# A change to a kernel

A Trainium2 kernel in raw Bass. Each change is traced through the code before it is run; then its result is given, and at the end why.

## The inputs

From the reference program:

~~~python
D_MODEL = 1024
BATCH = 1
SEQ = 256
DEPTH = 1
HEAD_DIM = 64
A_HEADS = 8
B_HEADS = 8
N_SELF_HEADS = A_HEADS + B_HEADS
W_A = A_HEADS * HEAD_DIM
W_B = B_HEADS * HEAD_DIM
MOBA_BLOCK = 256
MOBA_TOPK = 3
MOBA_Q_CHUNK = 64
Q_BLOCK = 128
DSA_KV_RANK = 256
IDX_HEADS = 8
IDX_DIM = 32
DSA_TOPK = 256
REL_BUCKETS = 32
REL_MAX_DIST = 128
X_HEADS = 4
W_X = X_HEADS * HEAD_DIM
MEM_LEN = 256
N_GROUPS = 4
EXPERTS_PER_GROUP = 8
N_EXPERTS = N_GROUPS * EXPERTS_PER_GROUP
EXPERT_TOPK = 2
D_EXPERT = 512
MOE_BLOCK = 256
EPS = 1e-6
NEG = -1e30
OFF_AQ = 0
OFF_AK = OFF_AQ + W_A
OFF_AV = OFF_AK + W_A
OFF_BQ = OFF_AV + W_A
OFF_CKV = OFF_BQ + W_B
OFF_IQ = OFF_CKV + DSA_KV_RANK
OFF_IK = OFF_IQ + IDX_HEADS * IDX_DIM
OFF_IW = OFF_IK + IDX_DIM
OFF_GA = OFF_IW + IDX_HEADS
OFF_GB = OFF_GA + D_MODEL
IN_COLS = OFF_GB + D_MODEL
kernel_name = 'hybrid_moba_dsa_hmoe_block'
_drawn_inputs = setup_inputs
def setup_inputs(seed: int = 0) -> dict:
    key = jax.random.key(seed)
    ks = jax.random.split(key, 26)
    def nrm(k, shape, scale):
        return jax.random.normal(k, shape, jnp.float32) * scale
    def gain(k, shape):
        return 1.0 + 0.02 * jax.random.normal(k, shape, jnp.float32)
    L = DEPTH
    return {
        'x': nrm(ks[0], (BATCH, SEQ, D_MODEL), 1.0),
        'mem': nrm(ks[1], (BATCH, MEM_LEN, D_MODEL), 1.0),
        'rel_bias': nrm(ks[2], (REL_BUCKETS, N_SELF_HEADS), 0.5),
        'final_norm': gain(ks[3], (D_MODEL,)),
        'norm_mix': gain(ks[4], (L, D_MODEL)),
        'w_in': nrm(ks[5], (L, D_MODEL, IN_COLS), D_MODEL ** -0.5),
        'ckv_norm': gain(ks[6], (L, DSA_KV_RANK)),
        'w_uk': nrm(ks[7], (L, DSA_KV_RANK, W_B), DSA_KV_RANK ** -0.5),
        'w_uv': nrm(ks[8], (L, DSA_KV_RANK, W_B), DSA_KV_RANK ** -0.5),
        'w_oa': nrm(ks[9], (L, W_A, D_MODEL), W_A ** -0.5),
        'w_ob': nrm(ks[10], (L, W_B, D_MODEL), W_B ** -0.5),
        'w_out': nrm(ks[11], (L, D_MODEL, D_MODEL), D_MODEL ** -0.5),
        'norm_x': gain(ks[12], (L, D_MODEL)),
        'mem_norm': gain(ks[13], (L, D_MODEL)),
        'wq_x': nrm(ks[14], (L, D_MODEL, W_X), D_MODEL ** -0.5),
        'wk_x': nrm(ks[15], (L, D_MODEL, W_X), D_MODEL ** -0.5),
        'wv_x': nrm(ks[16], (L, D_MODEL, W_X), D_MODEL ** -0.5),
        'wo_x': nrm(ks[17], (L, W_X, D_MODEL), W_X ** -0.5),
        'norm_moe': gain(ks[18], (L, D_MODEL)),
        'w_group': nrm(ks[19], (L, D_MODEL, N_GROUPS), D_MODEL ** -0.5),
        'b_group': nrm(ks[20], (L, N_GROUPS), 0.01),
        'w_router': nrm(ks[21], (L, D_MODEL, N_EXPERTS), D_MODEL ** -0.5),
        'b_router': nrm(ks[22], (L, N_EXPERTS), 0.01),
        'w1': nrm(ks[23], (L, N_EXPERTS, D_MODEL, D_EXPERT), D_MODEL ** -0.5),
        'w3': nrm(ks[24], (L, N_EXPERTS, D_MODEL, D_EXPERT), D_MODEL ** -0.5),
        'w2': nrm(ks[25], (L, N_EXPERTS, D_EXPERT, D_MODEL), D_EXPERT ** -0.5),
    }
def setup_inputs(seed=0):
    import zlib
    import numpy as np
    out = dict(_drawn_inputs(seed))
    spreads = {}
    factors = {'final_norm': 9.034,
     'ckv_norm': 4.828,
     'norm_x': 4.887,
     'mem_norm': 4.769,
     'b_group': 33.496,
     'b_router': 43.473,
     'norm_moe': 8.0}
    for name, (base, spread) in spreads.items():
        noise = np.random.default_rng([zlib.crc32(name.encode()), seed]).standard_normal(out[name].shape)
        drawn = base * np.exp(spread * noise) if base else spread * noise
        out[name] = jnp.asarray(drawn.astype(out[name].dtype))
    for name, factor in factors.items():
        out[name] = (out[name] * factor).astype(out[name].dtype)
    return out
~~~

## The kernel

This version passes the check below. Parts that the changes do not touch are left out, as marked.

~~~python
import math
from contextlib import ExitStack
import numpy as np
import concourse.bass as bass
from concourse import mybir
ALU = mybir.AluOpType
ACT = mybir.ActivationFunctionType
AX_X = mybir.AxisListType.X
F32 = mybir.dt.float32
F32R = mybir.dt.float32r
I32 = mybir.dt.int32
P = 128
T, D = 256, 1024
TT = T // P
KD = D // P
HEADS, HD = 8, 64
W_HEADS = HEADS * HD
RANK = 256
IDX_HEADS, IDX_DIM = 8, 32
TOPK = min(256, T // 4)
BUCKETS, MAX_DIST = 32, 128
MEM, X_HEADS = 256, 4
W_X = X_HEADS * HD
GROUPS, PER_GROUP = 4, 8
EXPERTS = GROUPS * PER_GROUP
D_E = 512
FC = D_E // P
N_RT = GROUPS + EXPERTS
EPS = 1e-6
NEG = -1e30
TAKEN = -3e38
SCALE = HD ** -0.5
C_AQ, C_AK, C_AV, C_BQ = (i * W_HEADS for i in range(4))
C_CKV = 4 * W_HEADS
C_IQ = C_CKV + RANK
C_IK = C_IQ + IDX_HEADS * IDX_DIM
C_GA = C_IK + IDX_DIM + IDX_HEADS
C_GB = C_GA + D
SLOTS = 32
SHARE = P // SLOTS
STEPS = EXPERTS // SHARE
ROUNDS = T // SLOTS
RING = 3
MOE_SLOTS = [6, 7, 1, 2, 3, 4, 5, 8, 0]
MOE_RING = len(MOE_SLOTS)
SLOT = 4096
MOE_CHUNKS = 12
UNROLL = 2
TURNS = STEPS // UNROLL
TURN_CHUNKS = UNROLL * MOE_CHUNKS
K_ID, K_LT, K_ONE, K_CAUSAL = 0, P, 2 * P, 3 * P
K_SLOT = K_CAUSAL + 3 * P
K_N = K_SLOT + SLOTS
def shape_constants():
    c = np.zeros((P, K_N), np.float32)
    p = np.arange(P)[:, None]
    i = np.arange(P)[None, :]
    c[:, K_ID:K_ID + P] = p == i
    c[:, K_LT:K_LT + P] = p < i
    c[:, K_ONE:K_ONE + P] = 1.0
    c[:, K_CAUSAL:K_CAUSAL + P] = np.where(i > p, NEG, 0.0)
    c[:, K_CAUSAL + P:K_CAUSAL + 3 * P] = np.where(np.arange(T)[None, :] > p + P, NEG, 0.0)
    c[:, K_SLOT:K_SLOT + SLOTS] = 1 + np.arange(SLOTS)
    dist = T - 1 - np.arange(T + P)
    exact = BUCKETS // 2
    b = np.zeros((BUCKETS, T + P), np.float32)
    for m, n in enumerate(dist):
        if n < 0:
            continue
        if n >= exact:
            n = min(exact + int(math.log(n / exact) / math.log(MAX_DIST / exact) * (BUCKETS - exact)), BUCKETS - 1)
        b[n, m] = 1.0
    below = np.broadcast_to(np.where(dist < 0, NEG, 0.0).astype(np.float32), (2 * HEADS, T + P))
    return c, b, np.ascontiguousarray(below)
JOBS = (["iq", "ikw", "ckv", "ckvT", "aq0", "aq1", "ak0", "ak1", "av0", "av1", "km", "vm"]
        + [f"ga{i}" for i in range(4)]
        + ["kb0", "kb1", "vb0", "vb1", "bq0", "bq1", "gb0", "gb1", "gb2", "oa0", "gb3", "oa1", "oa2", "oa3"]
        + [f"ob{i}" for i in range(4)]
        + [f"out{i}" for i in range(4)] + ["qx", "ox0", "ox1"] + [f"xo{i}" for i in range(4)])
CHUNKS = ["ckv_iq", "aq", "ak", "av", "kx_vx", "ga0", "ga1", "uk_uv", "bq", "gb0", "gb1",
          "oa", "ob", "out0", "out1", "qx_ox"]
LAST_JOB = {"ckv_iq": "ckv", "aq": "aq1", "ak": "ak1", "av": "av1", "kx_vx": "vm", "ga0": "ga1", "ga1": "ga3",
            "uk_uv": "vb1", "bq": "bq1", "gb0": "gb1", "gb1": "gb3", "oa": "oa3", "ob": "ob3", "out0": "out1",
            "out1": "out3", "qx_ox": "xo3"}
PARTS = {"uk_uv": 2, "kx_vx": 2, "qx_ox": 2}
assert (len(CHUNKS) - 1) % RING == MOE_SLOTS[-1]
SPLITS = (["iq", "ikw", "ckv", "aq0", "aq1", "ak0", "ak1", "av0", "av1", "km", "vm"] + [f"ga{i}" for i in range(4)]
          + ["bq0", "bq1", "gb0", "gb1", "gb2", "oa0", "gb3", "oa1", "oa2", "oa3"]
          + [f"ob{i}" for i in range(4)] + [f"out{i}" for i in range(4)] + ["qx"])
SLOT_JOBS = [[], ["km", "vm"], ["ga0", "ga1"], ["ga2", "ga3"], ["bq0", "bq1"], ["gb0", "gb1"], ["gb2", "oa0"],
             ["gb3", "oa1"], ["oa2", "oa3"]]
POOL_LOW = ("oa0", "oa1", "oa3", "ob1", "ob3", "out1")
IKW = 4 * IDX_DIM + IDX_HEADS
def low_parts(name):
    by_pool = name in POOL_LOW
    return by_pool, sum((n in POOL_LOW) == by_pool for n in SPLITS[:SPLITS.index(name) + 1])
def landed(name):
    c = CHUNKS.index(name)
    return c % RING, 16 * sum(PARTS.get(CHUNKS[i], 1) for i in range(c % RING, c + 1, RING))
def moe_unit(q):
    j = q % MOE_CHUNKS
    if j < 8:
        return j // 2 % 2, 2 * (j // 4) + j % 2
    return 2, j - 8
def unit_of(matrix, e):
    return 4 * (e // 2) + 2 * matrix + e % 2 if matrix < 2 else 8 + e
def moe_slot(q):
    return MOE_SLOTS[q % MOE_RING]
def moe_landed(q):
    s = moe_slot(q)
    same = [i for i in range(TURN_CHUNKS) if moe_slot(i) == s]
    own = sum(PARTS.get(CHUNKS[i], 1) for i in range(s, len(CHUNKS), RING)) if s < RING else 0
    return 16 * (own + sum(i <= q for i in same)), 16 * len(same)
def used_before(q):
    last = [i for i in range(-TURN_CHUNKS, q) if moe_slot(i % TURN_CHUNKS) == moe_slot(q)][-1]
    return last + 1
def decoder_layer(nc, x, mem, rel_bias, final_norm, norm_mix, w_in, ckv_norm, w_uk, w_uv, w_oa, w_ob,
                  w_out, norm_x, mem_norm, wq_x, wk_x, wv_x, wo_x, norm_moe, w_group, b_group,
                  w_router, b_router, w1, w3, w2, consts, buckets, below, out):
    with ExitStack() as ctx:
        def sb(name, shape, dt=F32):
            return ctx.enter_context(nc.sbuf_tensor(name, shape, dt))
        def sem(name):
            return ctx.enter_context(nc.semaphore(name))
        slots_own = sb("slots_own", [P, RING, SLOT])
        with ExitStack() as early:
            def sb_early(name, shape):
                return early.enter_context(nc.sbuf_tensor(name, shape, F32R))
            o_parts = sb_early("o_parts", [P, 4, 4, T])
            w_high = sb_early("w_high", [P, 2, 2048])
            w_low = sb_early("w_low", [P, 2, 2048])
        oA, oB = (o_parts[:, 0], o_parts[:, 1]), (o_parts[:, 2], o_parts[:, 3])
        tT_high, tT_low = (o_parts[:, i:i + 2].rearrange("p a b t -> p (a b) t") for i in (0, 2))
        slots_late = sb("slots_late", [P, 3, SLOT])
        attn_data = sb("attn_data", [P, 2, SLOT])
        x_sb = sb("x_sb", [P, TT, D])
        xn = sb("xn", [P, TT, D])
        with ExitStack() as early:
            h_high, h_low = (early.enter_context(nc.sbuf_tensor(f"h_{p}", [P, KD, T], F32R)) for p in ("high", "low"))
        slot_last = sb("slot_last", [P, SLOT])
        ring = ([slots_own[:, i, :] for i in range(RING)] + [slots_late[:, i, :] for i in range(3)]
                + [attn_data[:, i, :] for i in range(2)] + [slot_last[:]])
        ga = sb("ga", [P, KD, T])
        gb = sb("gb", [P, KD, T])
        bias = attn_data[:, 0, :].rearrange("p (h c) -> p h c", h=2 * HEADS)
        aqT, akT, kbT = (attn_data[:, 1, i * 1024:(i + 1) * 1024].rearrange("p (a b) -> p a b", a=4) for i in range(3))
        av = attn_data[:, 1, 3072:4096].rearrange("p (a b) -> p a b", a=TT)
        bqT = sb("bqT", [P, 4, T])
        vb = sb("vb", [P, TT, W_HEADS])
        iqT = sb("iqT", [P, 2, T])
        ikT = sb("ikT", [P, T])
        iw = sb("iw", [P, TT, IDX_HEADS])
        ckvn = sb("ckvn", [P, TT, RANK])
        memory_kv_data = sb("memory_kv_data", [P, D])
        kmT = memory_kv_data[:, 0:512].rearrange("p (a b) -> p a b", a=2)
        vm = memory_kv_data[:, 512:1024].rearrange("p (a b) -> p a b", a=2)
        score = sb("score", [P, 3 * P])
        logit = xn[:].rearrange("p a b -> p (a b)")[:, 0:12 * P].rearrange("p (i h c) -> p i h c", i=2, h=2)
        probT = sb("probT", [P, 2, 2, 3 * P])
        const = sb("const", [P, K_N])
        w_ikw = sb("w_ikw", [P, KD, IDX_DIM + IDX_HEADS])
        w_rt = sb("w_rt", [P, KD, GROUPS + EXPERTS])
        b_rt = sb("b_rt", [P, GROUPS + EXPERTS])
        gain = sb("gain", [P, 5, KD])
        qscale = sb("qscale", [P, TT])
        gain_c = sb("gain_c", [P, 2])
        rel_sb = sb("rel_sb", [BUCKETS, 2 * HEADS])
        half = sb("half", [P, 2])
        ssq = sb("ssq", [P, 6, 2])
        var = sb("var", [P, 6, 2])
        rstd = sb("rstd", [P, 6, 2])
        top8 = sb("top8", [P, 2, 8])
        nmax = sb("nmax", [P, 8, 4])
        esum = sb("esum", [P, 8, 4])
        erec = sb("erec", [P, 8, 4])
        xnmax = sb("xnmax", [P, X_HEADS, 2])
        xsum = sb("xsum", [P, X_HEADS, 2])
        xrec = sb("xrec", [P, X_HEADS, 2])
        rs = sb("rs", [P, 4, TT])
        rl = sb("rl", [P, TT, GROUPS + EXPERTS])
        wanted = sb("wanted", [P, TT, 2, 8])
        most = sb("most", [P, 1])
        most_i = sb("most_i", [P, 1], I32)
        mem_sb = ga[:].rearrange("p a b -> p (a b)").rearrange("p (t d) -> p t d", t=TT)
        junk = gb
        relu = xn
        relu4 = relu[:].rearrange("p a b -> p (a b)")[:, 0:4 * 3 * P].rearrange("p (h c) -> p h c", h=4)
        bias_rows = probT[0:2 * HEADS, 0, 0, :]
        one_hot = probT[0:BUCKETS, 1, 0, :]
        below_sb = probT[0:2 * HEADS, 1, 1, :]
        ckvT = iqT
        qxT = iqT
        unpicked = score
        oxT = ckvn
        def flat(buf):
            return buf.rearrange("p a b -> p (a b)")
        xprob = flat(ga[:]).rearrange("p (h t m) -> p h t m", h=X_HEADS, t=TT)
        xprobT = flat(gb[:]).rearrange("p (h m t) -> p h m t", h=X_HEADS, m=2)
        rt = flat(gb[:])[:, 0:14 * TT * EXPERTS].rearrange(
            "p (n t e) -> p n t e", n=14, t=TT)
        fgain = memory_kv_data[:]
        xT = ga
        rlT = probT[0:N_RT, 0, 0, 0:T]
        xeT = flat(ga[:, 0:4]).rearrange("p (k s) -> p k s", k=KD)
        y_sb = flat(ga[:, 4:8])
        silu_sb = flat(bqT[:])[:, 0:D_E]
        act_sb = flat(bqT[:])[:, D_E:2 * D_E]
        actT = flat(vb[:])[:, 0:D_E].rearrange("p (f s) -> p f s", f=FC)
        selwT = flat(vb[:])[:, D_E:D_E + T]
        sel = iqT[:, 0].rearrange("p (t e s) -> p t e s", t=TT, e=SHARE)
        selw = iqT[:, 1].rearrange("p (t e s) -> p t e s", t=TT, e=SHARE)
        ident = const[:, K_ID:K_ID + P]
        ps = ctx.enter_context(nc.psum_tensor("ps", [P, 8, 512], F32))
        turned = ps[:, 2:6, :].rearrange("p b (k t) -> p (b k) t", k=2)
        bias_dram = nc.dram_tensor("bias_rows_dram", [2 * HEADS, T + P], F32).ap()
        bias_rep = nc.dram_tensor("bias_rep_dram", [2 * HEADS, P, T + P], F32).ap()
        mem_in, ident_in, const_in, gain_in = sem("mem_in"), sem("ident_in"), sem("const_in"), sem("gain_in")
        iq_in = sem("iq_in")
        x_in = [sem(f"x_in{t}") for t in range(TT)]
        gain0_in = sem("gain0_in")
        small_in, tab_in, bias_out, bias_repeated, bias_in, fgain_in = (
            sem("small_in"), sem("tab_in"), sem("bias_out"), sem("bias_repeated"), sem("bias_in"), sem("fgain_in"))
        slot_in = [sem(f"slot_in{i}") for i in range(MOE_RING)]
        chunk_used = sem("chunk_used")
        half_set = sem("half_set")
        squares = [sem(f"squares{t}") for t in range(TT)]
        rstd_set = [sem(f"rstd_set{t}") for t in range(TT)]
        xn_set = [sem(f"xn_set{t}") for t in range(TT)]
        mem_scaled = [sem(f"mem_scaled{t}") for t in range(TT)]
        turn_done = sem("turn_done")
        h_high_set, h_low_set = sem("h_high_set"), sem("h_low_set")
        split_high = sem("split_high")
        low_set = (sem("low_set_v"), sem("low_set_p"))
        o_split, merge_added, merge_high = sem("o_split"), sem("merge_added"), sem("merge_high")
        biasrow_done, biasrow_set = sem("biasrow_done"), sem("biasrow_set")
        proj_done = [sem(f"proj_done{i}") for i in range(2)]
        proj_free = [sem(f"proj_free{i}") for i in range(2)]
        idx_done, relu_set, idx_added = sem("idx_done"), sem("relu_set"), sem("idx_added")
        csq_done, crstd_set = sem("csq_done"), sem("crstd_set")
        s_done, s_read, max_set, exp_set, prob_set = (
            sem("s_done"), sem("s_read"), sem("max_set"), sem("exp_set"), sem("prob_set"))
        probT_done, probT_copied_a, probT_copied_v = (
            sem("probT_done"), sem("probT_copied_a"), sem("probT_copied_v"))
        o_done, o_copied = sem("o_done"), sem("o_copied")
        gates_set = sem("gates_set")
        merged_set = sem("merged_set")
        resid_set = sem("resid_set")
        xs_done, xmax_set, xexp_set, xprob_set = (
            sem("xs_done"), sem("xmax_set"), sem("xexp_set"), sem("xprob_set"))
        xpT_done, xpT_copied_a, xpT_copied_v = sem("xpT_done"), sem("xpT_copied_a"), sem("xpT_copied_v")
        xresid_set = sem("xresid_set")
        router_set, xturned, xT_copied = sem("router_set"), sem("xturned"), sem("xT_copied")
        logitsT_done, logitsT_copied, logits_done, count_done, count_read, qscale_set = (
            sem("logitsT_done"), sem("logitsT_copied"), sem("logits_done"), sem("count_done"), sem("count_read"),
            sem("qscale_set"))
        rexp_asked, rexp_set = sem("rexp_asked"), sem("rexp_set")
        routed, most_set = sem("routed"), sem("most_set")
        sel_set, xe_done, xe_copied, selwT_done, selwT_copied = (
            sem("sel_set"), sem("xe_done"), sem("xe_copied"), sem("selwT_done"), sem("selwT_copied"))
        silu_set, act_set, actT_done, actT_copied = (
            sem("silu_set"), sem("act_set"), sem("actT_done"), sem("actT_copied"))
        y_left_done, y_copied_a, y_copied_v, added = (
            sem("y_left_done"), sem("y_copied_a"), sem("y_copied_v"), sem("added"))
        moe_done, fsq, frstd_set, gained, out_written = (
            sem("moe_done"), sem("fsq"), sem("frstd_set"), sem("gained"), sem("out_written"))
        out_set = [sem(f"out_set{t}") for t in range(TT)]
        dve_step, pool_step = sem("dve_step"), sem("pool_step")
        sel_made, moved = sem("sel_made"), sem("moved")
        ikw_in = sem("ikw_in")
        chunk_asked = sem("chunk_asked")
        def job(name):
            j = JOBS.index(name)
            return j % 2, j // 2 + 1
        def job_computed(eng, name):
            b, n = job(name)
            eng.wait_ge(proj_done[b], n)
            return ps[:, b, :]
        def job_evacuated(eng, name):
            b, n = job(name)
            eng.wait_ge(proj_free[b], n)
        def evacuates(ins, name):
            ins.then_inc(proj_free[job(name)[0]], 1)
        def chunk(name):
            return ring[CHUNKS.index(name) % RING]
        def w512(name):
            return chunk(name).rearrange("p (k n) -> p k n", k=KD)
        def halves(name):
            return chunk(name).rearrange("p (a k n) -> p a k n", a=2, k=KD)
        def weights(name):
            if name in ("iq", "ckv"):
                return "ckv_iq", halves("ckv_iq")[:, ("iq", "ckv").index(name)]
            if name in ("km", "vm"):
                return "kx_vx", halves("kx_vx")[:, ("km", "vm").index(name)]
            if name == "qx":
                return "qx_ox", halves("qx_ox")[:, 0]
            stem, i = name[:-1], int(name[-1])
            if stem in ("oa", "ob"):
                return stem, chunk(stem).rearrange("p (k n) -> p k n", k=4)[:, :, 256 * i:256 * i + 256]
            c = f"{stem}{i // 2}" if stem in ("ga", "gb", "out") else stem
            return c, w512(c)[:, :, 256 * (i % 2):256 * (i % 2) + 256]
        def part(buf, name):
            k, n = (KD, IKW) if name == "ikw" else weights(name)[1].shape[1:]
            return buf[:, SPLITS.index(name) % 2, 0:k * n].rearrange("p (k n) -> p k n", k=k)
        def pieces(name, buf):
            dst = part(buf, name)
            if name != "ikw":
                return [(weights(name)[1], dst)]
            keys = w_ikw[:, :, 0:IDX_DIM].unsqueeze(2).to_broadcast([P, KD, 4, IDX_DIM])
            return [(keys, dst[:, :, 0:4 * IDX_DIM].rearrange("p k (j d) -> p k j d", j=4)),
                    (w_ikw[:, :, IDX_DIM:], dst[:, :, 4 * IDX_DIM:])]
        def chunk_landed(eng, name):
            s, v = landed(name)
            eng.wait_ge(slot_in[s], v)
        def weights_landed(eng, name):
            if name == "ikw":
                eng.wait_ge(ikw_in, 16)
            elif name == "iq":
                eng.wait_ge(iq_in, 16)
            else:
                chunk_landed(eng, weights(name)[0])
        def weights_split(eng, name):
            by_pool, n = low_parts(name)
            eng.wait_ge(low_set[by_pool], n)
        def low_weights(eng, name):
            eng.wait_ge(split_high, SPLITS.index(name) + 1)
            for (src, low), (_, high) in zip(pieces(name, w_low), pieces(name, w_high)):
                m = eng.tensor_tensor(low, src, high.bitcast(F32), ALU.subtract)
            m.then_inc(low_set[low_parts(name)[0]], 1)
# ... lines 329 to 332 left out
            def cols(c0, n):
                return w_in2.rearrange("(p k) n -> p k n", k=KD)[:, :, c0:c0 + n]
            def chunk_done(name):
                if name in SPLITS:
                    weights_split(sp, SPLITS[SPLITS.index(name) - 1])
                    weights_split(sp, name)
                else:
                    job_computed(sp, name)
            def fill(name, parts):
                c = CHUNKS.index(name)
                if c >= RING:
                    chunk_done(LAST_JOB[CHUNKS[c - RING]])
                at = 0
                for src in parts:
                    n = src.shape[1] * src.shape[2]
                    dst = chunk(name)[:, at:at + n].rearrange("p (k n) -> p k n", n=src.shape[2])
                    sp.dma_start(dst, src).then_inc(slot_in[c % RING], 16)
                    at += n
# ... lines 351 to 400 left out
            def load(q, e0):
                matrix, e = moe_unit(q)
                src = expert_weights[matrix][:, bass.ds(e0 + (q // MOE_CHUNKS) * SHARE + e, 1), :]
                s = moe_slot(q)
                sp.dma_start(ring[s].unsqueeze(1), src).then_inc(slot_in[s], 16)
            def load_part(turn, expert, first, end):
                used = [sp.snap(turn * TURN_CHUNKS + used_before(q)) for q in range(first, end)]
                e0 = sp.snap(expert)
                for q in range(first, end):
                    sp.wait_ge(chunk_used, used[q - first])
                    sp.sem_inc(chunk_asked, 1)
                    load(q, e0)
            def load_rest(r, first_part_loaded):
                per_turn = UNROLL * SHARE
                if not first_part_loaded:
                    load_part(r * TURNS, 0, 0, MOE_RING)
                with sp.Fori(0, TURNS - 1) as g:
                    load_part(r * TURNS + g, g * per_turn, MOE_RING, TURN_CHUNKS)
                    load_part(r * TURNS + g + 1, g * per_turn + per_turn, 0, MOE_RING)
                load_part(r * TURNS + (TURNS - 1), (TURNS - 1) * per_turn, MOE_RING, TURN_CHUNKS)
# ... lines 421 to 448 left out
            def turn(src, ready):
                for t in range(TT):
                    pe.wait_ge(ready[t], 1)
                    for b in range(4):
                        for k in range(2 * b, 2 * b + 2):
                            m = pe.transpose(turned[:, k, t * P:(t + 1) * P], src[:, t, k * P:(k + 1) * P], ident)
                        if t == TT - 1:
                            m.then_inc(turn_done, 1)
            def turn_residual(b):
                pe.wait_ge(resid_set, b + 1)
                for k in range(2 * b, 2 * b + 2):
                    for t in range(TT):
                        m = pe.transpose(turned[:, k, t * P:(t + 1) * P], x_sb[:, t, k * P:(k + 1) * P], ident)
                m.then_inc(turn_done, 1)
            h = (h_high, h_low)
            def h_ready(n):
                def ready(k):
                    if k % 2 == 0:
                        pe.wait_ge(h_low_set, 4 * n + k // 2 + 1)
                return ready
            def begin(name):
                b, n = job(name)
                if n > 1:
                    pe.wait_ge(proj_free[b], n - 1)
                return ps[:, b, :]
            def end(ins, name):
                ins.then_inc(proj_done[job(name)[0]], 1)
            def columns(name, w, src, blocks, width):
                o = begin(name)
                kk = w.shape[1]
                for i, c in enumerate(blocks):
                    for k in range(kk):
                        m = pe.matmul(o[:, i * width:(i + 1) * width], w[:, k, c * P:(c + 1) * P], src[:, k, :],
                                      start=(k == 0), stop=(k == kk - 1))
                end(m, name)
                return m
            def rows(name, w, src, tiles, c0, n):
                o = begin(name)
                kk = w.shape[1]
                for i, t in enumerate(tiles):
                    for k in range(kk):
                        m = pe.matmul(o[:, i * n:(i + 1) * n], src[:, k, t * P:(t + 1) * P], w[:, k, c0:c0 + n],
                                      start=(k == 0), stop=(k == kk - 1))
                end(m, name)
                return m
# ... lines 494 to 507 left out
            def split_rows(name, src, ready=None):
                o = begin(name)
                weights_split(pe, name)
                wh, wl = part(w_high, name), part(w_low, name)
                for t in range(TT):
                    for k in range(KD):
                        if ready and t == 0:
                            ready(k)
                        for j, (w, x_) in enumerate(((wh, src[0]), (wl, src[0]), (wh, src[1]))):
                            m = pe.matmul(o[:, t * 256:(t + 1) * 256], x_[:, k, t * P:(t + 1) * P], w[:, k, :],
                                          start=(k + j == 0), stop=(k == KD - 1 and j == 2))
                end(m, name)
# ... lines 520 to 548 left out
            def index_logits(b):
                for h in range(4):
                    q = 32 * h
                    pe.matmul(ps[:, 2 + h, 0:P], iqT[q:q + 32, b, 0:P], ikT[q:q + 32, 0:P], start=True, stop=True)
                    m = pe.matmul(ps[:, 2 + h, P:3 * P], iqT[q:q + 32, b, P:T], ikT[q:q + 32, :],
                                  start=True, stop=True)
                m.then_inc(idx_done, 1)
# ... lines 556 to 591 left out
            def turn_probs(n):
                pe.wait_ge(prob_set, n + 1)
                if n >= 1:
                    pe.wait_ge(o_split, n)
                for h in range(2):
                    if n >= 1:
                        pe.wait_ge((probT_copied_a, probT_copied_v)[h], n)
                    for c in range(3):
                        m = pe.transpose(ps[:, 6 + h, c * P:(c + 1) * P], logit[:, n % 2, h, c * P:(c + 1) * P], ident)
                    m.then_inc(probT_done, 1)
# ... lines 602 to 620 left out
            def latent():
                job_evacuated(pe, "ckvT")
                chunk_landed(pe, "uk_uv")
                w = chunk("uk_uv")[:, 0:2048].rearrange("p (a k n) -> p a k n", a=2, k=2)
                columns("kb0", w[:, 0], ckvT, (0, 1), T)
                columns("kb1", w[:, 0], ckvT, (2, 3), T)
                rows("vb0", w[:, 1], ckvT, (0,), 0, 512)
                rows("vb1", w[:, 1], ckvT, (1,), 0, 512)
# ... lines 629 to 647 left out
            def merged_ready(k):
                if k % 2 == 0:
                    pe.wait_ge(merged_set, k // 2 + 1)
# ... lines 651 to 686 left out
            def turn_for_router(i):
                pe.wait_ge(xresid_set, i + 1)
                for j in range(4):
                    k = 4 * (i % 2) + j
                    m = pe.transpose(ps[:, 2 + i, j * P:(j + 1) * P], x_sb[:, i // 2, k * P:(k + 1) * P], ident)
                m.then_inc(xturned, 1)
            def route(t):
                for k in range(KD):
                    if k % 4 == 0:
                        pe.wait_ge(xT_copied, 2 * t + k // 4 + 1)
                    m = pe.matmul(ps[0:N_RT, 6 + t, 0:P], w_rt[:, k, :], xT[:, k, t * P:(t + 1) * P],
                                  start=(k == 0), stop=(k == KD - 1))
                m.then_inc(logitsT_done, 1)
# ... lines 700 to 718 left out
            def start_sum(t):
                for c in range(2):
                    pe.matmul(ps[:, 2 * t + c, :], ident, x_sb[:, t, 512 * c:512 * c + 512],
                              start=True, stop=True, skip_group_check=True)
# ... lines 723 to 742 left out
                def unit(matrix, e):
                    q = u * MOE_CHUNKS + unit_of(matrix, e)
                    value, per_turn = moe_landed(q)
                    pe.wait_ge(slot_in[moe_slot(q)], turn * per_turn + value)
                    return ring[moe_slot(q)].rearrange("p (k n) -> p k n", k=KD if matrix < 2 else FC)
# ... lines 748 to 801 left out
            def round_of_steps(r):
                with pe.Fori(0, TURNS) as g:
                    for u in range(UNROLL):
                        expert_step(g + r * TURNS, u)
# ... lines 806 to 814 left out
        def _(act):
            def square(src, n, t, junk, signal):
                return act.activation(junk, src, ACT.Square, accum_out=ssq[:, n, t:t + 1]).then_inc(signal, 1)
            def scaled(src, n, t):
                return act.activation(xn[:, t, :].rearrange("p (k q) -> p k q", k=KD),
                                      src.rearrange("p (q k) -> p k q", k=KD), ACT.Copy, scale=rstd[:, n, t:t + 1])
            def split_turned(n, b, g, high):
                act.wait_ge(turn_done, 4 * n + b + 1)
                for k in range(2 * b, 2 * b + 2):
                    m = act.activation(high[:, k, :], turned[:, k, :], ACT.Copy, scale=gain[:, g, k:k + 1])
                m.then_inc(h_high_set, 1)
            def split_weights(u):
                name = SPLITS[u]
                weights_landed(act, name)
                if u >= 2:
                    job_computed(act, SPLITS[u - 2])
                for src, dst in pieces(name, w_high):
                    m = act.activation(dst, src, ACT.Copy)
                m.then_inc(split_high, 1)
            def after(name):
                u = SPLITS.index(name) + 2
                if u < len(SPLITS):
                    split_weights(u)
            def copy_job(name, dst, src=None):
                o = job_computed(act, name)
                evacuates(act.activation(dst, o if src is None else src(o), ACT.Copy), name)
# ... lines 841 to 878 left out
            def pair(buf, i):
                return buf[:, 2 * i:2 * i + 2, :].rearrange("p a b -> p (a b)")
            def by_rows(o):
                return o.rearrange("p (t n) -> p t n", t=TT)
# ... lines 883 to 889 left out
            def exps(n):
                act.wait_ge(max_set, n + 1)
                for h in range(2):
                    for t in range(TT):
                        seg = slice(0, P) if t == 0 else slice(P, 3 * P)
                        j = 2 * h + t
                        m = act.activation(logit[:, n % 2, h, seg], logit[:, n % 2, h, seg], ACT.Exp,
                                           bias=nmax[:, n, j:j + 1], accum_out=esum[:, n, j:j + 1])
                m.then_inc(exp_set, 1)
            def copy_probT(n):
                act.wait_ge(probT_done, 2 * n + 1)
                if n >= 2:
                    act.wait_ge(o_done, n - 1)
                act.activation(probT[:, n % 2, 0, :], ps[:, 6, 0:3 * P], ACT.Copy).then_inc(probT_copied_a, 1)
            def copy_o(n):
                act.wait_ge(o_done, n + 1)
                dst = (oA if n < 4 else oB)[0][:, n % 4, :]
                act.activation(dst.rearrange("p (t c) -> p t c", t=TT), ps[:, 6:8, 3 * P:4 * P],
                               ACT.Copy).then_inc(o_copied, 1)
            def gate_job(branch, i):
                o = job_computed(act, f"{branch}{i}")
                buf = ga if branch == "ga" else gb
                m = act.activation(pair(buf, i), o, ACT.Tanh, scale=0.5)
                evacuates(m, f"{branch}{i}")
# ... lines 914 to 948 left out
            def cross_exp(h):
                act.wait_ge(xmax_set, h + 1)
                for t in range(TT):
                    m = act.activation(xprob[:, h, t, :], ps[:, 2 + h, t * MEM:(t + 1) * MEM], ACT.Exp,
                                       scale=qscale[:, t:t + 1], bias=xnmax[:, h, t:t + 1],
                                       accum_out=xsum[:, h, t:t + 1])
                m.then_inc(xexp_set, 1)
            def cross_copy(h):
                act.wait_ge(xpT_done, h + 1)
                act.activation(xprobT[:, h].rearrange("p a b -> p (a b)"), ps[:, 6, :], ACT.Copy).then_inc(xpT_copied_a, 1)
# ... lines 959 to 983 left out
            def expert_step(turn, u):
                it = turn * UNROLL + u
                act.wait_ge(selwT_done, it + 2)
                act.wait_ge(added, it + 1)
                act.activation(selwT, ps[:, 7, 0:T], ACT.Copy).then_inc(selwT_copied, 1)
                act.wait_ge(chunk_used, it * MOE_CHUNKS + 8)
                act.wait_ge(act_set, it + 1)
                act.activation(silu_sb, ps[:, 4, :].rearrange("p (q f) -> p f q", f=FC), ACT.Silu).then_inc(silu_set, 1)
                act.wait_ge(y_left_done, it + 1)
                act.activation(y_sb[:, 0:512], ps[:, 4, :], ACT.Copy).then_inc(y_copied_a, 1)
            for signal in (selwT_copied, y_copied_a):
                act.sem_inc(signal, 1)
            def round_of_steps(r):
                with act.Fori(0, TURNS) as g:
                    for u in range(UNROLL):
                        expert_step(g + r * TURNS, u)
# ... lines 1000 to 1013 left out
        def _(dve):
            steps = [0]
            def mark(ins):
                steps[0] += 1
                ins.then_inc(dve_step, 1)
            def then(ins):
                mark(ins)
                dve.wait_ge(dve_step, steps[0])
            def wait_marked():
                dve.wait_ge(dve_step, steps[0])
            def square(src, n, junk):
                dve.tensor_tensor_reduce(junk, src, src, 1.0, 0.0, ALU.mult, ALU.add,
                                         ssq[:, n, 1:2]).then_inc(squares[1], 1)
            def scaled(src, n):
                return dve.tensor_scalar(xn[:, 1, :].rearrange("p (k q) -> p k q", k=KD),
                                         src.rearrange("p (q k) -> p k q", k=KD), rstd[:, n, 1:2], None, ALU.mult)
            def split_turned(i, b, g, high, low):
                dve.wait_ge(h_high_set, 4 * i + b + 1)
                for k in range(2 * b, 2 * b + 2):
                    m = dve.scalar_tensor_tensor(low[:, k, :], turned[:, k, :], gain[:, g, k:k + 1],
                                                 high[:, k, :].bitcast(F32), ALU.mult, ALU.subtract)
                m.then_inc(h_low_set, 1)
            def after(name):
                u = SPLITS.index(name) + 2
                if u < len(SPLITS) and SPLITS[u] not in POOL_LOW:
                    low_weights(dve, SPLITS[u])
            dve.memset(half[:], -0.5).then_inc(half_set, 1)
            dve.memset(wanted[:], -TAKEN)
# ... lines 1042 to 1045 left out
            dve.wait_ge(gain0_in, 16)
            low_weights(dve, SPLITS[0])
            for b in range(4):
                split_turned(0, b, 0, h_high, h_low)
            low_weights(dve, SPLITS[1])
            dve.wait_ge(tab_in, 48)
            dve.wait_ge(biasrow_done, 1)
# ... lines 1053 to 1117 left out
            def normalise(n):
                dve.wait_ge(exp_set, n + 1)
                then(dve.reciprocal(erec[:, n, :], esum[:, n, :]))
                for h in range(2):
                    for t in range(TT):
                        m = dve.tensor_scalar(logit[:, n % 2, h, segs[t]], logit[:, n % 2, h, segs[t]],
                                              erec[:, n, 2 * h + t:2 * h + t + 1], None, ALU.mult)
                m.then_inc(prob_set, 1)
            def copy_probT(n):
                dve.wait_ge(probT_done, 2 * n + 2)
                if n >= 2:
                    dve.wait_ge(o_done, n - 1)
                dve.tensor_copy(probT[:, n % 2, 1, :], ps[:, 7, 0:3 * P]).then_inc(probT_copied_v, 1)
            def split_o(n):
                dve.wait_ge(o_copied, n + 1)
                high, low = oA if n < 4 else oB
                dve.tensor_tensor(low[:, n % 4, :].rearrange("p (t c) -> p t c", t=TT), ps[:, 6:8, 3 * P:4 * P],
                                  high[:, n % 4, :].bitcast(F32).rearrange("p (t c) -> p t c", t=TT),
                                  ALU.subtract).then_inc(o_split, 1)
            def pair(buf, i):
                return buf[:, 2 * i:2 * i + 2, :].rearrange("p a b -> p (a b)")
            for n in range(9):
                names = SLOT_JOBS[n]
                if n == 6:
                    dve.wait_ge(gates_set, 1)
                for i, name in enumerate(names):
                    if name[:2] == "oa":
                        o = job_computed(dve, name)
                        part_a = pair(ga, int(name[2]))
                        evacuates(dve.tensor_tensor(part_a, o, part_a, ALU.mult), name)
                    if i == 0:
                        after(name)
                if n >= 1:
                    copy_probT(n - 1)
                if n < 8:
                    logits(n)
                if n >= 1:
                    split_o(n - 1)
                if names:
                    after(names[1])
                if n < 8:
                    normalise(n)
            dve.wait_ge(gates_set, 2)
            for i in range(4):
                o = job_computed(dve, f"ob{i}")
                evacuates(dve.tensor_tensor(pair(gb, i), o, pair(gb, i), ALU.mult), f"ob{i}")
                job_evacuated(dve, f"ob{i}")
                job_evacuated(dve, f"oa{i}")
                dve.tensor_tensor(pair(ga, i), pair(ga, i), pair(gb, i), ALU.add).then_inc(merge_added, 1)
                after(f"ob{i}")
                dve.wait_ge(merge_high, i + 1)
                dve.tensor_tensor(pair(h_low, i), pair(ga, i), pair(h_high, i).bitcast(F32),
                                  ALU.subtract).then_inc(merged_set, 1)
            def add_residual(name, part_x, signal, shaped=lambda o: o):
                o = job_computed(dve, name)
                evacuates(dve.tensor_tensor(part_x, shaped(o), part_x, ALU.add), name)
                job_evacuated(dve, name)
                dve.sem_inc(signal, 1)
            dve.wait_ge(small_in, 16 * 7)
            dve.tensor_tensor(w_rt[:], w_rt[:], gain[:, 4, :].unsqueeze(2).to_broadcast([P, KD, N_RT]),
                              ALU.mult).then_inc(router_set, 1)
            for i in range(4):
                add_residual(f"out{i}", x_sb[:, :, 256 * i:256 * i + 256], resid_set,
                             lambda o: o.rearrange("p (t n) -> p t n", t=TT))
                after(f"out{i}")
                if i:
                    split_turned(2, i - 1, 2, tT_high, tT_low)
            split_turned(2, 3, 2, tT_high, tT_low)
            square(x_sb[:, 1, :], 2, xn[:, 1, :])
            for t in range(TT):
                dve.wait_ge(rstd_set[t], 3)
            dve.tensor_scalar(qscale[:], rstd[:, 2, :], SCALE, None, ALU.mult).then_inc(qscale_set, 1)
            dve.wait_ge(qscale_set, 1)
            def cross_max(h):
                dve.wait_ge(xs_done, h + 1)
                then(dve.tensor_reduce(xnmax[:, h, :], ps[:, 2 + h, :].rearrange("p (t m) -> p t m", t=TT), AX_X,
                                       ALU.max, negate=True))
                dve.tensor_tensor(xnmax[:, h, :], xnmax[:, h, :], qscale[:], ALU.mult).then_inc(xmax_set, 1)
            def cross_normalise(h):
                dve.wait_ge(xexp_set, h + 1)
                then(dve.reciprocal(xrec[:, h, :], xsum[:, h, :]))
                for t in range(TT):
                    m = dve.tensor_scalar(xprob[:, h, t, :], xprob[:, h, t, :], xrec[:, h, t:t + 1], None, ALU.mult)
                m.then_inc(xprob_set, 1)
            def cross_copy(h):
                dve.wait_ge(xpT_done, h + 1)
                dve.tensor_copy(xprobT[:, h].rearrange("p a b -> p (a b)"), ps[:, 7, :]).then_inc(xpT_copied_v, 1)
            cross_max(0)
            cross_max(1)
            cross_normalise(0)
            cross_max(2)
            cross_normalise(1)
            cross_max(3)
            cross_normalise(2)
            cross_copy(1)
            cross_normalise(3)
            cross_copy(3)
            for i in range(4):
                add_residual(f"xo{i}", x_sb[:, i // 2, 512 * (i % 2):512 * (i % 2) + 512], xresid_set)
            square(x_sb[:, 1, :], 3, xn[:, 1, :])
            dve.memset(rt[:, 0, :, 0:8], 2 * NEG)
            for t in range(TT):
                dve.wait_ge(rstd_set[t], 4)
                dve.wait_ge(logits_done, t + 1)
                m = dve.scalar_tensor_tensor(rl[:, t, :], ps[:, 6 + t, P:P + N_RT], rstd[:, 3, t:t + 1], b_rt[:],
                                             ALU.mult, ALU.add)
            then(m)
            group = rl[:, :, 0:GROUPS]
            padded, em, picked = rt[:, 0, :, 0:8], rt[:, 1], rt[:, 2]
            dve.tensor_copy(rt[:, 0, :, 0:GROUPS], group)
            then(dve.tensor_reduce(wanted[:, :, 0, 0], group, AX_X, ALU.max))
            for t in range(TT):
                m = dve.match_replace(rt[:, 4, t, 0:8], wanted[:, t, 0, :], padded[:, t, :], TAKEN)
            then(m)
            then(dve.tensor_scalar(rt[:, 3, :, 0:GROUPS], rt[:, 4, :, 0:GROUPS], TAKEN / 2, NEG, ALU.is_gt, ALU.mult))
            then(dve.tensor_tensor(em.rearrange("p t (g e) -> p t g e", g=GROUPS),
                                   rl[:, :, GROUPS:].rearrange("p t (g e) -> p t g e", g=GROUPS),
                                   rt[:, 3, :, 0:GROUPS].unsqueeze(3).to_broadcast([P, TT, GROUPS, PER_GROUP]), ALU.add))
            for t in range(TT):
                m = dve.max(rt[:, 5, t, 0:8], em[:, t, :])
            then(m)
            then(dve.tensor_copy(wanted[:, :, 1, 0:2], rt[:, 5, :, 0:2]))
            for t in range(TT):
                m = dve.match_replace(picked[:, t, :], wanted[:, t, 1, :], em[:, t, :], TAKEN)
            then(m)
            chosen = rt[:, 8]
            dve.tensor_scalar(chosen, picked, TAKEN / 2, None, ALU.is_lt).then_inc(routed, 1)
            dve.tensor_tensor(rt[:, 12, :, 0:GROUPS], group, wanted[:, :, 0, 0:1].to_broadcast([P, TT, GROUPS]),
                              ALU.subtract)
            dve.tensor_tensor(rt[:, 10], em, wanted[:, :, 1, 0:1].to_broadcast([P, TT, EXPERTS]),
                              ALU.subtract).then_inc(rexp_asked, 1)
            dve.wait_ge(rexp_set, 1)
            dve.wait_ge(routed, 1)
            dve.tensor_reduce(rs[:, 0, :], rt[:, 13, :, 0:GROUPS], AX_X, ALU.add)
            then(dve.tensor_tensor(rt[:, 6], rt[:, 7], chosen, ALU.mult))
            then(dve.tensor_reduce(rs[:, 1, :], rt[:, 6], AX_X, ALU.add))
            then(dve.tensor_tensor(rs[:, 2, :], rs[:, 0, :], rs[:, 1, :], ALU.mult))
            then(dve.reciprocal(rs[:, 3, :], rs[:, 2, :]))
            weight = rt[:, 11]
            then(dve.tensor_tensor(weight, rt[:, 6], rs[:, 3, :].unsqueeze(2).to_broadcast([P, TT, EXPERTS]), ALU.mult))
            dve.wait_ge(count_done, 1)
            place = rt[:, 9]
            dve.scalar_tensor_tensor(place, ps[:, 6, 0:2 * EXPERTS].rearrange("p (t e) -> p t e", t=TT), 1.0,
                                     rt[:, 8], ALU.add, ALU.mult).then_inc(moved, 1)
            dve.tensor_reduce(most[:], ps[:, 6, 2 * EXPERTS:3 * EXPERTS], AX_X, ALU.max).then_inc(count_read, 1)
            dve.wait_ge(count_read, 1)
            dve.tensor_copy(most_i[:], most[:]).then_inc(most_set, 1)
            slots = const[:, K_SLOT:K_SLOT + SLOTS].unsqueeze(1).unsqueeze(1).to_broadcast([P, TT, SHARE, SLOTS])
            def expert_step(turn, u, expert, r):
                it = turn * UNROLL + u
                e0 = dve.snap(expert)
                dve.wait_ge(moved, r + 1)
                dve.wait_ge(selwT_done, it + 1)
                dve.tensor_tensor(sel, place[:, :, bass.ds(e0, SHARE)].unsqueeze(3).to_broadcast([P, TT, SHARE, SLOTS]),
                                  slots, ALU.is_equal).then_inc(sel_made, 1)
                dve.wait_ge(sel_made, it + 1)
                dve.tensor_tensor(selw, sel, weight[:, :, bass.ds(e0, SHARE)].unsqueeze(3).to_broadcast(
                    [P, TT, SHARE, SLOTS]), ALU.mult).then_inc(sel_set, 1)
                for b in range(2):
                    dve.wait_ge(xe_done, it * 2 + b + 1)
                    dve.tensor_tensor(xeT[:, 4 * b:4 * b + 4, :], ps[:, 6 + b, :].rearrange("p (k s) -> p k s", k=4),
                                          gain[:, 3, 4 * b:4 * b + 4].unsqueeze(2).to_broadcast([P, 4, P]),
                                      ALU.mult).then_inc(xe_copied, 1)
                dve.wait_ge(silu_set, it + 1)
                dve.wait_ge(actT_done, it + 1)
                dve.tensor_tensor(act_sb, ps[:, 5, :].rearrange("p (q f) -> p f q", f=FC),
                                  silu_sb.rearrange("p (f q) -> p f q", f=FC), ALU.mult).then_inc(act_set, 1)
                dve.wait_ge(actT_done, it + 2)
                dve.tensor_copy(actT.rearrange("p f s -> p (f s)"), ps[:, 6, :]).then_inc(actT_copied, 1)
                dve.wait_ge(chunk_used, it * MOE_CHUNKS + MOE_CHUNKS)
                dve.wait_ge(added, it + 1)
                dve.tensor_copy(y_sb[:, 512:1024], ps[:, 5, :]).then_inc(y_copied_v, 1)
            for signal in (actT_copied, y_copied_v, act_set):
                dve.sem_inc(signal, 1)
            def round_of_steps(r):
                with dve.Fori(0, TURNS) as g:
                    for u in range(UNROLL):
                        expert_step(g + r * TURNS, u, g * (UNROLL * SHARE) + u * SHARE, r)
            round_of_steps(0)
            dve.wait_ge(most_set, 1)
            fullest = dve.value_load(most_i[0:1, 0:1], min_val=0, max_val=T)
            with dve.If(fullest > SLOTS):
                with dve.Fori(1, ROUNDS) as r:
                    with dve.If(fullest > r * SLOTS):
                        dve.tensor_scalar(place, place, -float(SLOTS), None, ALU.add).then_inc(moved, 1)
                        round_of_steps(r)
            dve.wait_ge(fgain_in, 16)
            dve.wait_ge(moe_done, 1)
            for t in (1, 0):
                if t == 0:
                    dve.wait_ge(fsq, 1)
                dve.tensor_tensor(xn[:, t, :].rearrange("p (c n) -> p c n", c=2), ps[:, 2 * t:2 * t + 2, :],
                                  fgain.rearrange("p (c n) -> p c n", c=2), ALU.mult).then_inc(gained, 1)
            dve.wait_ge(gained, 2)
            dve.wait_ge(frstd_set, 1)
            dve.tensor_scalar(xn[:, 0, :], xn[:, 0, :], rstd[:, 5, 0:1], None, ALU.mult).then_inc(out_set[0], 1)
        @block.gpsimd
        def _(pool):
            steps = [0]
            def inverse_rms(n, t, width, signal):
                steps[0] += 1
                pool.tensor_scalar(var[:, n, t], ssq[:, n, t], 1.0 / width, EPS, ALU.mult, ALU.add).then_inc(pool_step, 1)
                pool.wait_ge(pool_step, steps[0])
                pool.tensor_tensor(rstd[:, n, t], var[:, n, t], half[:, t], ALU.pow).then_inc(signal, 1)
            def of_d_model(n):
                for t in range(TT):
                    pool.wait_ge(squares[t], n + 1)
                    inverse_rms(n, slice(t, t + 1), D, rstd_set[t])
            pool.wait_ge(half_set, 1)
            of_d_model(0)
            of_d_model(1)
            pool.wait_ge(csq_done, 2)
            inverse_rms(4, slice(0, 2), RANK, crstd_set)
            def finish_gates(buf, branch):
                for i in range(4):
                    job_evacuated(pool, f"{branch}{i}")
                pool.tensor_scalar(buf[:], buf[:], 0.5, 0.5, ALU.mult, ALU.add).then_inc(gates_set, 1)
            finish_gates(ga, "ga")
            for name in POOL_LOW:
                low_weights(pool, name)
                if name == "oa3":
                    finish_gates(gb, "gb")
            of_d_model(2)
            of_d_model(3)
            for t in range(TT):
                pool.wait_ge(fsq, t + 1)
                inverse_rms(5, slice(t, t + 1), D, frstd_set)
NAMES = ["x", "mem", "rel_bias", "final_norm", "norm_mix", "w_in", "ckv_norm", "w_uk", "w_uv", "w_oa", "w_ob",
         "w_out", "norm_x", "mem_norm", "wq_x", "wk_x", "wv_x", "wo_x", "norm_moe", "w_group", "b_group",
         "w_router", "b_router", "w1", "w3", "w2"]
def kernel(**inputs):
    import concourse.bacc as bacc
    from concourse.bass_utils import run_bass_kernel_spmd
    nc = bacc.Bacc("TRN2", target_bir_lowering=False, num_devices=1)
    arrays = {name: np.ascontiguousarray(inputs[name]) for name in NAMES}
    arrays["consts"], arrays["buckets"], arrays["below"] = shape_constants()
    args = [nc.dram_tensor(f"in_{n}", a.shape, mybir.dt.from_np(a.dtype), kind="ExternalInput").ap()
            for n, a in arrays.items()]
    out = nc.dram_tensor("out", (1, T, D), F32, kind="ExternalOutput").ap()
    decoder_layer(nc, *args, out)
    r = run_bass_kernel_spmd(nc, [{f"in_{n}": a for n, a in arrays.items()}], core_ids=[0])
    return r.results[0]["out"]
~~~

## The check

Each version is built for the chip and then run in the instruction-level simulator with its race detector on. The run must end, and the outputs must be finite and agree with the reference within bounds. A version can fail by a data race, a semaphore race, a deadlock, NaN or inf, wrong values, a read of memory that it has not written, or a refusal by the build. The simulator fills memory that was never written with NaN and refuses most reads of bytes that still belong to an earlier tile.

## Change 1, to the kernel above

~~~diff
--- before.py
+++ after.py
@@ -89,7 +89,7 @@
           + [f"ob{i}" for i in range(4)] + [f"out{i}" for i in range(4)] + ["qx"])
 SLOT_JOBS = [[], ["km", "vm"], ["ga0", "ga1"], ["ga2", "ga3"], ["bq0", "bq1"], ["gb0", "gb1"], ["gb2", "oa0"],
              ["gb3", "oa1"], ["oa2", "oa3"]]
-POOL_LOW = ("oa0", "oa1", "oa3", "ob1", "ob3", "out1")
+POOL_LOW = ()
 IKW = 4 * IDX_DIM + IDX_HEADS
 def low_parts(name):
     by_pool = name in POOL_LOW
@@ -1333,10 +1333,7 @@
                     job_evacuated(pool, f"{branch}{i}")
                 pool.tensor_scalar(buf[:], buf[:], 0.5, 0.5, ALU.mult, ALU.add).then_inc(gates_set, 1)
             finish_gates(ga, "ga")
-            for name in POOL_LOW:
-                low_weights(pool, name)
-                if name == "oa3":
-                    finish_gates(gb, "gb")
+            finish_gates(gb, "gb")
             of_d_model(2)
             of_d_model(3)
             for t in range(TT):
~~~

### Trace

1. Hunk one sets `POOL_LOW = ()`. It changes `low_parts`, the DVE filter in `after`, and the increments and waits on `low_set`. The six names oa0, oa1, oa3, ob1, ob3 and out1 move to the DVE; the buffers are `w_low`, `w_high` and the chunk slots. Hunk two removes the Pool loop and calls `finish_gates(gb, "gb")` right after the `ga` one, touching `gb`, `proj_free` and `gates_set`.

2. Is each of the six low parts still made exactly once? `after(name)` handles index + 2. In `SPLITS`, gb1=18, oa0=20, gb3=21, oa1=22, oa2=23, oa3=24, ob0=25, ob1=26, ob3=28, out1=30. So gb1 gives oa0, oa0 gives oa1, oa1 gives oa3, oa3 gives ob1, ob1 gives ob3, and ob3 gives out1. Every caller is printed: `after(names[1])` in slots 5 to 8, and `after(f"ob{i}")`. Coverage is complete, in increasing index order.

3. Do the counts agree? `by_pool` is now always False, so n = index + 1: iq waits for 1, oa0 for 21, out1 for 31, qx for 34. `low_weights` increments `low_set[0]` once per name, always from the DVE. PE and SP compute their values through the same function. `low_set[1]` has neither increments nor waits left in the printed code. The old expression was True for the six names, and no printed line hardcodes a count.

4. Can a new DVE subtraction overwrite `w_low` while PE reads it? It waits `split_high` >= u+1; ACT gives that only after `job_computed(act, SPLITS[u - 2])`. For oa1 (22, half 0), oa0 (20, half 0) has been computed. That wait also puts the landed source and the high copy before the read. The operands are SBUF tensors of [P, 4, 256] for oa and ob and [P, 8, 256] for out1, 1024 or 2048 of 2048 elements, the operation the DVE runs for oa2 and out0. No PSUM or new alignment enters.

5. Does the DVE now block itself in slot 5? Its order is `after("gb0")`, `copy_probT(4)`, `logits(5)`, `split_o(4)`, then oa0 low, then `normalise(5)`. oa0 low needs the gb1 job and chunk `oa`. Chunk 11 goes into slot 2 once bq0 and bq1 are split (low_set 17); bq1 is split after ga3, in slot 3. gb1's low part was made in slot 4 by `after("bq1")`. None of these needs `normalise(5)`.

6. In slot 6, gb3 low comes first, then `job_computed(oa0)` with oa0 low already made in slot 5. oa1 low follows `split_o(5)`; its requirement that oa0 be computed was already met at i=1. In slot 7, oa1 is computed from the low part of slot 6, and oa3 low closes the slot. In slot 8, ob0 low, the oa3 job, then ob1 low; chunk `ob` waits only for gb0 and gb1 splits. ACT's call sites are left out. ga3 low already sits at that place in slot 2, needing ACT's split before `normalise(2)`; whether oa0 has the same ACT place is not printed.

7. In the ob loop, ob3 low follows `merge_added` 2 and precedes the wait on `merge_high` 2. ACT needs ob1 computed, which the DVE has seen. out1 low follows `merge_added` 4 and needs ob3 computed and chunk `out0`, whose refill depends on gb2 and gb3 low. `qx_ox` waits for ob2 and ob3 low, 28 and 29, both made before the out loop. No printed wait runs backwards.

8. Can the earlier `gb` pass touch unfinished gates? It waits gb0 to gb3: jobs 22, 23, 24, 26, giving `proj_free` 12 and 13 and 14 on bank 0 and 12 on bank 1. `begin` makes each count belong to one job. All four Tanh writes therefore precede the in-place update, and the DVE reads `gb` after `gates_set` 2.

9. Can the second `gates_set` increment meet the wait for 1? gb3 needs its low part, made in slot 6 after `dve.wait_ge(gates_set, 1)`. The second increment is thus ordered behind that wait.

10. Did the removed Pool waits on `split_high` protect later Pool work? `of_d_model(2)` waits `squares[t]` >= 3 and uses its own columns of `ssq`, `var` and `rstd`; it does not use the low parts.

11. The riskiest new access is oa1's low part before `normalise(6)`, closed by `job_computed(dve, name)` for oa0 and by `split_high`, given ACT's unseen order. Nothing printed yields a race or a cycle; the forecast is a pass, with deadlock the remaining risk.

Verdict before the run: it passes the check (chance of passing: 85 in 100).

### Result

The version passed the check. It also gave the right result on a Trainium2 chip.

## Why change 1 passed

A near version deadlocked:

~~~text
DeadlockException: Deadlock detected!
simulate(): machine quiescent with 18 timeline(s) still parked — deadlock:
  core 0 I-119: parked on SemWait { wait: SyncWait { sync_type: semaphore, id: 137, ant_name: Some("low_set_v"), wait_mode: sem_ge_imm, wait_value: Some(28), wait_reg: None }, receive_overhead_ns: 0 }
  core 0 I-2264: parked on SemWait { wait: SyncWait { sync_type: semaphore, id: 146, ant_name: Some("proj_free0"), wait_mode: sem_ge_imm, wait_value: Some(16), wait_reg: None }, receive_overhead_ns: 12 }
[cut]
~~~

From that version to this one:

~~~diff
--- before.py
+++ after.py
@@ -1334,8 +1334,5 @@
                 pool.tensor_scalar(buf[:], buf[:], 0.5, 0.5, ALU.mult, ALU.add).then_inc(gates_set, 1)
             finish_gates(ga, "ga")
-            for name in POOL_LOW:
-                low_weights(pool, name)
-                if name == "oa3":
-                    finish_gates(gb, "gb")
+            finish_gates(gb, "gb")
             of_d_model(2)
             of_d_model(3)
~~~

The rule comes from the code: a `wait_ge` passes only if enough increments are issued. With `POOL_LOW = ()`, the riskiest place is the second `gates_set` increment, because the old code called `finish_gates(gb, "gb")` only inside `for name in POOL_LOW`, under `if name == "oa3"`. The passing version calls it unconditionally after the `ga` one. Pool then waits for gb0 to gb3 to be evacuated, and `dve.wait_ge(gates_set, 2)` is met.

The near version still had the loop, over an empty tuple, so `gates_set` stays at 1 and the DVE stops before its ob loop. That loop evacuates ob0 and, through `after("ob0")`, makes the low part of ob2. The message fits: `low_set_v` 28 is ob2's count (index 27 in `SPLITS`), likely awaited by the SP in `chunk_done("ob3")`. `proj_free0` 16 is ob0's evacuation (job 30, bank 0), likely awaited by the PE in `begin("ob2")`. The message gives instruction numbers, semaphores and values but no engine, and the DVE's own wait is not in the uncut part.

Moving the six low parts to the DVE holds because `low_parts` and `after` read the same tuple: each name is made once, in `SPLITS` order, and `low_set[0]` counts index + 1. In the original kernel the `oa3` entry of `POOL_LOW` triggered the call.

The trace in hindsight. The forecast was right. Step 8 decided it: the `gb` pass has its inputs; steps 2 and 3 closed the move of the six low parts.

Step 7 is loose in "whose refill depends on gb2 and gb3 low". `out0` refills the slot of `gb1`, whose last job is gb3, and `SPLITS[SPLITS.index(name) - 1]` there is oa0: the waits are for oa0 and gb3, 21 and 22. Both are made before the ob loop, so the conclusion stands. Step 6 is loose in "oa3 low closes the slot": in slot 7 `normalise(7)` still follows `after(names[1])`, and oa3 low needs nothing from it.

Steps 5, 6, 7 and 11 rested on ACT call sites that are left out; the pass settles the doubt that step 6 raised about oa0, for the simulated run and the chip run.

To carry over. When a tuple that drives a loop is emptied, check what else the loop body does, such as a call under a condition on one name, and whether the waits on its increments still have a producer.
